# Last expert pair: context rows finished by PE accumulation with an identity matmul of the residual, ScalarE evacuation, and new completion counts for the output blocks

A Trainium2 kernel in raw Bass, reviewed for correctness before it was run.

## The reference

~~~python
import jax, jax.numpy as jnp
from jax import lax
import numpy as np
D_MODEL = 2048
BATCH = 1
SEQ = 128
DEPTH = 1
DEC_BATCH = 1
DEC_SEQ = 256
PAST_LEN = 128
GRID_W = 64
HEAD_DIM = 128
D_MIX = D_MODEL
D_ATTN = D_MIX // 2
D_CONV = D_MIX - D_ATTN
N_HEADS = D_ATTN // HEAD_DIM
N_KV_HEADS = 2
GQA_GROUP = N_HEADS // N_KV_HEADS
D_KV = N_KV_HEADS * HEAD_DIM
CONV_WIDTH = 3
N_EXPERTS = 16
EC_CAPACITY_FACTOR = 2
D_FF_EXPERT = D_MODEL // 2
Q_BLOCK = 128
ROPE_THETA = 10000.0
RMS_EPS = 1e-6
D_IN_PROJ = D_ATTN + 2 * D_KV + 3 * D_CONV
N_MOD = 6
kernel_name = "hybrid_attn_shortconv_ec_moe_dit_step"
def rms_norm(x, g):
    xf = x.astype(jnp.float32)
    y = xf * lax.rsqrt(jnp.mean(xf * xf, axis=-1, keepdims=True) + RMS_EPS)
    return (y * g.astype(jnp.float32)).astype(x.dtype)
def ada_modulation(cond, w_ada, b_ada):
    m = jax.nn.silu(cond) @ w_ada + b_ada
    return [p[:, None, :] for p in jnp.split(m, N_MOD, axis=-1)]
def axial_rope(x, rows):
    t = jnp.arange(rows * GRID_W)
    row = (t // GRID_W).astype(jnp.float32)
    col = (t % GRID_W).astype(jnp.float32)
    half = HEAD_DIM // 2
    inv_freq = ROPE_THETA ** (-jnp.arange(0, half, 2, dtype=jnp.float32) / half)
    def rotate(xa, pos):
        ang = pos[:, None] * inv_freq[None, :]
        cos = jnp.cos(ang)[None, :, None, :]
        sin = jnp.sin(ang)[None, :, None, :]
        x1, x2 = jnp.split(xa, 2, axis=-1)
        return jnp.concatenate([x1 * cos - x2 * sin, x1 * sin + x2 * cos], axis=-1)
    xf = x.astype(jnp.float32)
    out = jnp.concatenate([rotate(xf[..., :half], row), rotate(xf[..., half:], col)], axis=-1)
    return out.astype(x.dtype)
def block_attention(q, k, v):
    B, T = q.shape[0], q.shape[1]
    nb = T // Q_BLOCK
    qb = q.reshape(B, nb, Q_BLOCK, N_KV_HEADS, GQA_GROUP, HEAD_DIM).transpose(1, 0, 2, 3, 4, 5)
    scale = HEAD_DIM ** -0.5
    def one_block(qblk):
        s = jnp.einsum('bqkgd,bskd->bkgqs', qblk, k).astype(jnp.float32) * scale
        p = jax.nn.softmax(s, axis=-1).astype(v.dtype)
        return jnp.einsum('bkgqs,bskd->bqkgd', p, v)
    o = lax.map(one_block, qb)
    return o.transpose(1, 0, 2, 3, 4, 5).reshape(B, T, D_ATTN)
def short_conv(u, w):
    up = jnp.pad(u, ((0, 0), (1, 1), (0, 0)))
    return up[:, :-2] * w[0] + up[:, 1:-1] * w[1] + up[:, 2:] * w[2]
def ec_moe(h, w_router, w_gate, w_up, w_down):
    B, T, D = h.shape
    cap = EC_CAPACITY_FACTOR * T // N_EXPERTS
    logits = jnp.einsum('btd,de->bte', h, w_router).astype(jnp.float32)
    aff = jax.nn.softmax(logits, axis=-1)
    gate, idx = lax.top_k(jnp.swapaxes(aff, 1, 2), cap)
    xs = jax.vmap(lambda hb, ib: hb[ib])(h, idx)
    a = jnp.einsum('becd,edf->becf', xs, w_gate)
    u = jnp.einsum('becd,edf->becf', xs, w_up)
    y = jnp.einsum('becf,efd->becd', jax.nn.silu(a) * u, w_down)
    y = y * gate[..., None].astype(y.dtype)
    return jax.vmap(lambda ib, yb: jnp.zeros((T, D), yb.dtype).at[ib.reshape(-1)].add(yb.reshape(-1, D)))(idx, y)
def trunk_layer(x, cond, ctx_kv, rows, w_ada, b_ada, g_norm1, w_in, g_q, g_k, conv_w,
                g_attn_out, g_conv_out, w_out, g_norm2, w_router, w_gate, w_up, w_down):
    B, T, _ = x.shape
    sh1, sc1, g1, sh2, sc2, g2 = ada_modulation(cond, w_ada, b_ada)
    h = rms_norm(x, g_norm1) * (1 + sc1) + sh1
    proj = h @ w_in
    q, k, v, bg, cg, u = jnp.split(
        proj, [D_ATTN, D_ATTN + D_KV, D_ATTN + 2 * D_KV, D_ATTN + 2 * D_KV + D_CONV,
               D_ATTN + 2 * D_KV + 2 * D_CONV], axis=-1)
    q = rms_norm(q.reshape(B, T, N_HEADS, HEAD_DIM), g_q)
    k = rms_norm(k.reshape(B, T, N_KV_HEADS, HEAD_DIM), g_k)
    v = v.reshape(B, T, N_KV_HEADS, HEAD_DIM)
    if ctx_kv is None:
        attn = block_attention(q, k, v)
    else:
        q = axial_rope(q, rows)
        k = axial_rope(k, rows)
        k_ctx, v_ctx = ctx_kv
        attn = block_attention(q, jnp.concatenate([k_ctx, k], axis=1),
                               jnp.concatenate([v_ctx, v], axis=1))
    conv_out = bg * short_conv(cg * u, conv_w)
    mixed = jnp.concatenate([rms_norm(attn, g_attn_out), rms_norm(conv_out, g_conv_out)], axis=-1)
    x = x + g1 * (mixed @ w_out)
    h2 = rms_norm(x, g_norm2) * (1 + sc2) + sh2
    x = x + g2 * ec_moe(h2, w_router, w_gate, w_up, w_down)
    return x, k, v
def setup_inputs(seed: int = 0) -> dict:
    key = jax.random.key(seed)
    ks = jax.random.split(key, 24)
    f32 = jnp.float32
    nrm = lambda k, shape, s: jax.random.normal(k, shape, f32) * s
    d_in_s = D_MODEL ** -0.5
    return {
        "x_prompt": nrm(ks[0], (BATCH, SEQ, D_MODEL), 1.0),
        "x_sample": nrm(ks[1], (DEC_BATCH, DEC_SEQ, D_MODEL), 1.0),
        "cache_k": nrm(ks[2], (DEC_BATCH, DEPTH, PAST_LEN, N_KV_HEADS, HEAD_DIM), 1.0),
        "cache_v": nrm(ks[3], (DEC_BATCH, DEPTH, PAST_LEN, N_KV_HEADS, HEAD_DIM), 1.0),
        "c": nrm(ks[4], (DEC_BATCH, D_MODEL), 1.0),
        "c_ctx": nrm(ks[5], (D_MODEL,), 1.0),
        "w_ada": nrm(ks[6], (DEPTH, D_MODEL, N_MOD * D_MODEL), 0.5 * d_in_s),
        "b_ada": nrm(ks[7], (DEPTH, N_MOD * D_MODEL), 0.02),
        "g_norm1": 1.0 + nrm(ks[8], (DEPTH, D_MODEL), 0.02),
        "w_in": nrm(ks[9], (DEPTH, D_MODEL, D_IN_PROJ), d_in_s),
        "g_q": 1.0 + nrm(ks[10], (DEPTH, HEAD_DIM), 0.02),
        "g_k": 1.0 + nrm(ks[11], (DEPTH, HEAD_DIM), 0.02),
        "conv_w": nrm(ks[12], (DEPTH, CONV_WIDTH, D_CONV), CONV_WIDTH ** -0.5),
        "g_attn_out": 1.0 + nrm(ks[13], (DEPTH, D_ATTN), 0.02),
        "g_conv_out": 1.0 + nrm(ks[14], (DEPTH, D_CONV), 0.02),
        "w_out": nrm(ks[15], (DEPTH, D_MIX, D_MODEL), D_MIX ** -0.5),
        "g_norm2": 1.0 + nrm(ks[16], (DEPTH, D_MODEL), 0.02),
        "w_router": nrm(ks[17], (DEPTH, D_MODEL, N_EXPERTS), d_in_s),
        "w_gate": nrm(ks[18], (DEPTH, N_EXPERTS, D_MODEL, D_FF_EXPERT), d_in_s),
        "w_up": nrm(ks[19], (DEPTH, N_EXPERTS, D_MODEL, D_FF_EXPERT), d_in_s),
        "w_down": nrm(ks[20], (DEPTH, N_EXPERTS, D_FF_EXPERT, D_MODEL), D_FF_EXPERT ** -0.5),
    }
def reference(x_prompt, x_sample, cache_k, cache_v, c, c_ctx, w_ada, b_ada, g_norm1, w_in,
              g_q, g_k, conv_w, g_attn_out, g_conv_out, w_out, g_norm2, w_router, w_gate,
              w_up, w_down):
    rows = x_sample.shape[1] // GRID_W
    y_prompt = x_prompt
    y_sample = x_sample
    new_k = []
    new_v = []
    for l in range(DEPTH):
        params = (w_ada[l], b_ada[l], g_norm1[l], w_in[l], g_q[l], g_k[l], conv_w[l],
                  g_attn_out[l], g_conv_out[l], w_out[l], g_norm2[l], w_router[l],
                  w_gate[l], w_up[l], w_down[l])
        y_prompt, k_ctx, v_ctx = trunk_layer(y_prompt, c_ctx[None, :], None, 0, *params)
        new_k.append(k_ctx)
        new_v.append(v_ctx)
        y_sample, _, _ = trunk_layer(y_sample, c, (cache_k[:, l], cache_v[:, l]), rows, *params)
    state_k = jnp.stack(new_k, axis=1)
    state_v = jnp.stack(new_v, axis=1)
    return (y_prompt, y_sample, state_k, state_v)
_drawn_inputs = setup_inputs
def setup_inputs(seed=0):
    import zlib
    import numpy as np
    out = dict(_drawn_inputs(seed))
    spreads = {}
    factors = {'g_norm1': 2.997, 'g_q': 8.0, 'g_attn_out': 8.0, 'g_conv_out': 8.0, 'g_norm2': 8.0}
    for name, (base, spread) in spreads.items():
        noise = np.random.default_rng([zlib.crc32(name.encode()), seed]).standard_normal(out[name].shape)
        drawn = base * np.exp(spread * noise) if base else spread * noise
        out[name] = __import__('jax').numpy.asarray(drawn.astype(out[name].dtype))
    for name, factor in factors.items():
        out[name] = (out[name] * factor).astype(out[name].dtype)
    return out
~~~

## The kernel before

This version passed the check below.

Parts that the change does not touch are left out, as marked.

~~~python
from contextlib import ExitStack
import numpy as np
import concourse.bass as bass
from concourse import mybir
F32 = mybir.dt.float32
F32R = mybir.dt.float32r
ALU = mybir.AluOpType
ACT = mybir.ActivationFunctionType
AX_X = mybir.AxisListType.X
P = 128
D = 2048
KC = D // P
T_CTX, T_LAT = 128, 256
T = T_CTX + T_LAT
NT = T // P
HD = 128
NH, NKV = 8, 2
GROUP = NH // NKV
D_ATTN = NH * HD
D_CONV = D - D_ATTN
AC = D_ATTN // P
CCH = D_CONV // P
D_KV = NKV * HD
N_MOD = 6
NE = 16
FF = D // 2
FC = FF // P
CAP_CTX, CAP_LAT = 2 * T_CTX // NE, 2 * T_LAT // NE
CAP = CAP_CTX + CAP_LAT
PAIRS = NE // 2
ES = 64
PW = 2 * ES
assert CAP <= ES
GRID_W = 64
EPS = 1e-6
SCALE = HD ** -0.5
SLOT = 4096
BLK = 512
UC = 256
UNIT = 8 * UC
RAW = 3
PARTS = 2
BANK = 512
COLS = [(0, T_CTX), (T_CTX, T)]
STREAM = [2, 4, 5]
HERE = 1
EVENT_SETS = [[(m, k) for k in range(first, min(first + 2, KC + 1 if m < N_MOD - 1 else HERE))]
              for m in STREAM for first in range(0, KC + 1 if m < N_MOD - 1 else HERE, 2)]
SETS_Q = [(14, 2)]
SETS_KV = [(1, 3), (3, 2)]
SETS_CONV = {s: 3 + n for n, s in enumerate([0, 1, 3, 4, 6, 7, 9, 10, 12, 13, 15, 16, 17, 18, 19, 21])}
ORDER = [2, 4, 3, 5]
CONV_ADDS = [1, 2, 3, 4, 6, 8, 9, 10, 11, 13, 14, 15, 16, 17, 18, 19]
CONV_SUMS = 20
X_PARTS = 6
X_PART = KC * T // X_PARTS
ADDED = range(HERE, KC)
EARLY_ADDS = {21: 2, 22: 2}
EARLY = 4
X_EARLY, X_LATE_AT = 2, 30
ADDS_AT = {s: 2 for s in (2, 4, 5, 6, 7, 8, 9, 10, 11, 12, 13)} | {3: 1, 14: 3}
ADA_USES = 2 * KC + HERE + 1
BLOCKS = [(0, 768), (768, 768), (1536, 512)]
A_BUFS, B_BUFS = 8, 9
SPARED = [35, 36]
PIECES = [(0, (k,)) for k in range(KC)] + [(1, (k,)) for k in range(KC)] + [(2, (2 * n, 2 * n + 1)) for n in range(KC // 2)]
PIECE_ENDS = [KC, 2 * KC, 2 * KC + KC // 2]
PIECE_SEM = [k % A_BUFS for k in range(KC)] + [k % B_BUFS for k in range(KC)] + 2 * [7, 8, 0, 1]
PIECE_FREE = [max(k - A_BUFS + 1, 0) for k in range(KC)] + [9, 10, 11, 12, 13, 14, 15, 16, 16] + [KC + k - B_BUFS + 1 for k in range(B_BUFS, KC)] + \
    [24, 25, 26, 28] + [33, 34, 35, 0]
START_LOADS = [*range(12), "u0", *range(12, 19), "u1", *range(19, 24), "u2", *range(24, 28), "u3", *range(28, 34), "u4", 34, 35, "u5", 36, 37, "u6", 38, 39, "u7"]
PIECES_AT = {(0, 2): [16, 17], (1, 2): [18, 19, 20], (2, 2): [21, 22], (3, 2): [23, 24, 25], (4, 2): [26, 27, 28, 29], (5, 0): [30, 31],
             (6, 2): [32, 33], (7, 2): [34], (9, 2): [37], (10, 2): [38, 39]}
TURN_AT = {(5, 1, 0): 1, (11, 0, 1): 2}
U_Q = 8
IDLE_FROM, IDLE_PIECE, IDLE_H = 8, 5, 12
ATT = 2
CTX_UNITS = NH // 2
ATT_UNITS = CTX_UNITS + NH
ATT_END = ATT + 6 + ATT_UNITS - 1
C_ID, C_ROPE, C_IOTA = 0, P, P + 256
C_OFF = C_IOTA + ES
C_ALL = C_OFF + 1
V_C, V_CTX, V_G1, V_G2, V_GA, V_GC, V_TAP = 0, 16, 32, 48, 64, 72, 80
V_ALL = V_TAP + 3 * CCH
MATS = [("g", 0), ("u", 0), ("g", 1), ("d", 0), ("u", 1), ("d", 1)]
PER_PAIR = 2 * len(MATS)
RING = 8
WIDE = RING // 2
LAST = PER_PAIR * (PAIRS - 1)
FIRST_BANKS = [1, 2, 5, 6]
LAST_MATS = [("g", 0), ("u", 0), ("g", 1), ("u", 1)]
FULL = 3
TAIL = [(0, 512), (512, 512), (1024, 512), (1536, 256), (1792, 256)]
TAIL_BANKS = [2, 3, 6, 1, 4]
SENDS = [5, 7, 0, 2, 5, 7, 0, 3, 2, 5, 7, 0, 6, 3, 2]
RES_BANKS = [1, 5, 6, 7]
ROW_SENDS = [(c, t) for c in (0, 2, 1, 3) for t in range(NT)]
ROW_BANKS = [4, 5, 6, 7, 4, 5, 6, 7, 4, 5, 7, 0]
ROWS_LATE = 9
TAIL_ORDER = [("d", 0), ("d", 1), ("s", 0), ("d", 2), ("s", 1), ("d", 3), ("s", 2), ("d", 4), ("s", 3), ("s", 4)]
WIDE_AT = [4, 0, 2, 6]
FIRST_AT = {27: 4, 28: 5}
FIRST_LOADS = [0, 1, 7, 2, 3, 6]
HALF_FIRST = WIDE
ROWS_BANKS = [7, 1, 2, 5, 6]
def build(nc, x_prompt, x_sample, cache_k, cache_v, c, c_ctx, w_ada, b_ada, g_norm1, w_in, g_q, g_k, conv_w,
          g_attn_out, g_conv_out, w_out, g_norm2, w_router, w_gate, w_up, w_down, consts,
          y_prompt, y_sample, state_k, state_v):
    with ExitStack() as ctx:
        def sb(name, shape):
            return ctx.enter_context(nc.sbuf_tensor(name, shape, F32))
        def sem(name):
            return ctx.enter_context(nc.semaphore(name))
        def here():
            return -(-nc.sbuf_base // 32) * 32
        ring_at = here()
        ring = sb("ring", [P, RING, SLOT])
        res = sb("res", [P, KC * T])
        hid_at = here()
        hid = sb("hid", [P, KC * T])
        mix_at = here()
        mix = sb("mix", [P, KC * T])
        def parts_at(name, n, at):
            return nc.alloc_sbuf_tensor_at(name, [P, n], F32R, offset=at)
        raw = ring[:, 0:2, :].rearrange("p s n -> p (s n)")[:, 0:RAW * UNIT]
        w_parts = parts_at("w_parts", PARTS * 2 * UNIT, ring_at + 4 * RAW * UNIT)
        h_parts = parts_at("h_parts", 2 * KC * T, ring_at + 4 * 4 * SLOT)
        attn_parts = parts_at("attn_parts", 2 * AC * T, hid_at)
        conv_parts = parts_at("conv_parts", 2 * CCH * T, mix_at)
        hp = h_parts[:, :].rearrange("p (a k t) -> p a k t", a=2, t=T)
        ap = attn_parts[:, :].rearrange("p (a k t) -> p a k t", a=2, t=T)
# ... lines 133 to 142 left out
        h2_rows = x_rows
        y_rows = x_rows
        xhatT = mixT
        q_rows = mix[:, AC * T:AC * T + NT * D_ATTN].rearrange("p (n d) -> p n d", n=NT)
# ... lines 147 to 169 left out
        LO_EARLY = (cu_at - AC * T) // T
# ... lines 171 to 174 left out
        ssum = [late[:, 2 * T:3 * T], late[:, 3 * T:4 * T]]
        mod_rows = [late[:, 4 * T:4 * T + BANK]]
        start_rows = hid[:, cu_at + T:cu_at + T + BANK]
        b_width, c_size = BLOCKS[1][1] * 2, 2 * BLOCKS[2][1] * 2
        own = BLOCKS[1][0] // P * T
# ... lines 180 to 189 left out
        spared_sums = [hid[:, 2 * D // 2:3 * D // 2], hid[:, 3 * D // 2:4 * D // 2]]
        ada_buf = [ring[:, 7, 0:D], ring[:, 7, D:2 * D]]
        added_up = [ring[:, 6, 0:D], ring[:, 6, D:2 * D]]
        added_up_3 = [res[:, 0:D], res[:, D:2 * D]]
        early_up = [res[:, D:2 * D], res[:, 2 * D:3 * D]]
        chunk_3 = res[:, 2 * D:3 * D]
        x_copy = nc.dram_tensor("x_copy", (X_PARTS, P, X_PART), F32).ap()
        sq2, ssum2 = sq, ssum[0]
        ident = sb("ident", [P, P])
        iota_off = sb("iota", [P, ES + 1])
        iota, rank_off = iota_off[:, 0:ES], iota_off[:, ES:ES + 1]
        add_rows_of = sb("add_rows_of", [P, 33])
        early = sb("early", [P, 32 * KC + KC * NE + P + 256])
        cond = early[:, 0:32 * KC].rearrange("p (k n) -> p k n", k=KC)
        wr = early[:, 32 * KC:32 * KC + KC * NE].rearrange("p (k e) -> p k e", k=KC)
        ones = early[:, 32 * KC + KC * NE:32 * KC + KC * NE + P]
        rope = early[:, 32 * KC + KC * NE + P:]
        pick = early[:, 0:6 * ES]
        actT1 = early[:, 0:BANK]
        give = early[:, BANK:BANK + 9 * ES].rearrange("p (t s) -> p t s", t=NT)
        wr_gain = [rope, ssum[1][:, 0:KC * NE]]
        wr_gain3 = [w.rearrange("p (k e) -> p k e", k=KC) for w in wr_gain]
        shift_prod = mod_rows[0][:, 0:KC * NE]
        shift_sum = mod_rows[0][:, KC * NE:KC * NE + NT * NE].rearrange("p (t e) -> p t e", t=NT)
        vecT = sb("vecT", [P, V_ALL])
# ... lines 215 to 221 left out
        def moe_piece(n):
            moe_at[0] += n
            assert moe_at[0] <= KC * T
            return hid[:, moe_at[0] - n:moe_at[0]]
        xs = moe_piece(KC * PW).rearrange("p (k s) -> p k s", k=KC)
        act = moe_piece(BANK)
        actT = moe_piece(BANK)
        rt_at = moe_at[0]
        y_all = moe_piece(4 * BANK)
        y_sb = [y_all[:, 0:2 * BANK], y_all[:, 2 * BANK:]]
        give_at = hid_at + 4 * moe_at[0]
        giveT = [moe_piece(T), moe_piece(T)]
        slotP, affP = moe_piece(6 * PAIRS), moe_piece(6 * PAIRS)
        g2_cols = res[:, 0:KC * PW].rearrange("p (k s) -> p k s", k=KC)
        g2_slots = res[:, KC * PW:KC * PW + D]
        pickT = [parts_at(f"pickT{n}", T, give_at + 4 * n * T) for n in range(2)]
        y_hi = parts_at("y_hi", 4 * BLK, hid_at - 4 * 4 * BLK)
        y_lo = parts_at("y_lo", 4 * BLK, give_at - 4 * 4 * BLK)
        slot_aff, slot_aff_last = stat[:, 24:26], stat[:, 26:27]
        def row_block(tile, c):
            o = c % 2 * 2 * BLK + c // 2 * BLK
            return tile[:, o:o + BLK]
        rt = hid[:, rt_at:rt_at + 4 * BANK]
        lg_parts = rt[:, 0:T]
        RT = 64
        aff2 = rt[:, T:T + 2 * RT].rearrange("p (h e) -> p h e", h=2)
        work, mask, rank = (rt[0:RT, T + 2 * RT + n * T_LAT:T + 2 * RT + (n + 1) * T_LAT] for n in range(3))
        small_at = T + 2 * RT + 3 * T_LAT
        lg = rt[:, small_at:small_at + NT * NE].rearrange("p (n e) -> p n e", n=NT)
        r_small = rt[:, small_at + 64:small_at + 80]
        top8 = rt[0:RT, small_at + 96:small_at + 104]
        rstd2 = stat[:, 20:20 + NT]
        psum = ctx.enter_context(nc.psum_tensor("psum", [P, 8, BANK], F32))
# ... lines 255 to 268 left out
        moe_landed = [sem(f"moe_landed{n}") for n in range(WIDE)]
        tail_landed = [sem(f"tail_landed{n}") for n in range(len(TAIL))]
        full_landed = [sem(f"full_landed{n}") for n in range(2 * FULL)]
        moe_used, half_used, up_half_used = sem("moe_used"), sem("half_used"), sem("up_half_used")
# ... lines 273 to 291 left out
        aff_turned, rank_ready, rank_turned = sem("aff_turned"), sem("rank_ready"), sem("rank_turned")
        rows_turned, rows_out = sem("rows_turned"), sem("rows_out")
        first_gathered, first_xs = sem("first_gathered"), sem("first_xs")
        first_used, first_landed = sem("first_used"), sem("first_landed")
        pick_ready, gathered, xs_ready, xs_scaled = sem("pick_ready"), sem("gathered"), sem("xs_ready"), sem("xs_scaled")
        give_ready, give_turned, giveT_ready = sem("give_ready"), sem("give_turned"), sem("giveT_ready")
        sil_ready, act_ready, act_turned, actT_ready = sem("sil_ready"), sem("act_ready"), sem("act_turned"), sem("actT_ready")
        y_out, y_last, sent, added = sem("y_out"), sem("y_last"), sem("sent"), sem("added")
        last_out = sem("last_out")
        res_turned, res_out, g2_set, g2_turned, g2_out = sem("res_turned"), sem("res_out"), sem("g2_set"), sem("g2_turned"), sem("g2_out")
        y_hi_ready, y_lo_ready = sem("y_hi_ready"), sem("y_lo_ready")
        tail_y, tail_hi = sem("tail_y"), sem("tail_hi")
        y_scaled, row_sent, row_added = sem("y_scaled"), sem("row_sent"), sem("row_added")
        dve_chain = sem("dve_chain")
        state_out, y_stored = sem("state_out"), sem("y_stored")
        ada_rows = w_ada[0]
        in_rows = w_in[0].rearrange("(k p) n -> p k n", p=P)
        out_rows = w_out[0].rearrange("(k p) n -> p k n", p=P)
        gate_rows = w_gate.rearrange("a e d f -> (a e d) f")
        up_rows = w_up.rearrange("a e d f -> (a e d) f")
        down_rows = w_down.rearrange("a e f d -> (a e f) d")
        o_b = D_ATTN + 2 * D_KV
        o_c, o_u = o_b + D_CONV, o_b + 2 * D_CONV
        U_QKV = 2 * o_b // UC
        U_CONV = 2 * 3 * D_CONV // UC
        U_OUT = 2 * D // UC
        U_ALL = U_QKV + U_CONV + U_OUT
        OUT_UNITS = [(0, 0), (1, 0), (0, 1), (1, 1)] + [(b, half) for b in range(2, U_OUT // 2) for half in range(2)]
        DRAINED = [[], [], [0], [1, 2], [3]] + [[s - 1] for s in range(5, U_OUT + 1)]
        def full_rows(n, e):
            return ring[:, WIDE_AT[n] + e, :].rearrange("p (j n) -> p j n", j=2)
        def tail_slot(b, e):
            first, width = TAIL[b]
            at = 4 * first + 2 * width * e
            flat = ring[:, WIDE_AT[FULL]:WIDE_AT[FULL] + 2, :].rearrange("p s n -> p (s n)")
# ... lines 327 to 336 left out
        def _(sp):
# ... lines 338 to 340 left out
            def piece_load(n):
# ... lines 342 to 345 left out
                if n - 4 in SPARED:
                    sp.wait_ge(spared_added, 4 * (SPARED.index(n - 4) + 1))
                if b < 2:
                    src = ada_rows[ks[0] * P:(ks[0] + 1) * P, 0:2 * D].rearrange("p (m n) -> p m n", m=2)[:, :, col:col + width]
# ... lines 350 to 382 left out
            def perm_move(m):
                sp.wait_ge(mod_rows_out, ORDER.index(m) + 1)
                for j in range(4):
                    for n in range(2):
# ... lines 387 to 440 left out
            def tail_load(b, e):
                col, width = TAIL[b]
                sp.dma_start(tail_slot(b, e), down_pairs(e, 1, 1)[:, :, col:col + width]).then_inc(tail_landed[b], 16)
            for slot in FIRST_LOADS:
# ... lines 445 to 469 left out
            for j in range(HALF_FIRST, PER_PAIR):
                sp.wait_ge(moe_used, j + 1)
                expert_load((j + WIDE) // PER_PAIR, (j + WIDE) % PER_PAIR)
            with sp.Fori(1, PAIRS - 1) as i:
                for j in range(PER_PAIR):
                    sp.wait_ge(moe_used, PER_PAIR * i + (j + 1))
                    expert_load(i + (j + WIDE) // PER_PAIR, (j + WIDE) % PER_PAIR)
            for j in range(WIDE):
                sp.wait_ge(moe_used, LAST + j + 1)
                expert_load(PAIRS - 1, j + WIDE, mats=LAST_MATS)
            for n in range(FULL):
                sp.wait_ge(moe_used, LAST + WIDE + n + 1)
                for jj in range(2):
                    for e in range(2):
                        full_load(n, jj, e)
            sp.wait_ge(moe_used, LAST + WIDE + FULL + 1)
            for b in range(len(TAIL)):
                for e in range(2):
                    tail_load(b, e)
            for b, (col, width) in enumerate(TAIL):
                cols = slice(col, col + width)
                sp.wait_ge(last_out, NT * b + 1)
                sp.dma_start(y_prompt[0, :, cols], y_rows[:, 0, cols]).then_inc(y_stored, 16)
                sp.wait_ge(last_out, NT * (b + 1))
                sp.dma_start(y_sample[0, :, cols].rearrange("(n p) d -> p n d", p=P), y_rows[:, 1:NT, cols]).then_inc(y_stored, 16)
            sp.wait_ge(y_stored, 16 * 2 * len(TAIL))
        @block.gpsimd
        def _(pool):
            nc.gpsimd.memset(ones, 1.0).then_inc(ada_free, 1)
            nc.gpsimd.memset(cond, 0.0).then_inc(ada_free, 1)
            nc.gpsimd.memset(add_rows_of[:, 0:1], 0.0).then_inc(ones_set, 1)
            nc.gpsimd.memset(add_rows_of[:, 1:2], 1.0).then_inc(ones_set, 1)
            nc.gpsimd.memset(add_rows_of[:, 2:33], 0.0).then_inc(ones_set, 1)
            pool.wait_ge(w_used, PIECE_ENDS[-1] - len(SPARED) + 1)
            def ada_load(m, k, j, added=False):
                if added:
                    pool.wait_ge(add_done, 2 * (k - 2 - ADDED[0]) + 2)
                else:
                    pool.wait_ge(ada_free, k + (KC * STREAM.index(m) + 1))
                pool.dma_start(ada_buf[j], ada_rows[bass.ds(k * P, P), m * D:(m + 1) * D]).then_inc(ada_landed[j], 16)
            for m in STREAM[:-1]:
# ... lines 511 to 518 left out
        def _(pe):
            def mm(out, lhsT, rhs, start, stop):
                return nc.tensor.matmul(out, lhsT, rhs, start=start, stop=stop, skip_group_check=True)
            pe.wait_ge(ident_in, 16)
            def turn_groups(groups, src, banks, done, free):
                for g in groups:
                    free(g)
                    for j in range(4):
                        last = nc.tensor.transpose(banks[g % len(banks)][:, j * P:(j + 1) * P], src(g, j), ident[:, :])
                    last.then_inc(done, 1)
            def x_free(g):
# ... lines 530 to 535 left out
            pe.wait_ge(small_in, 16 * 10)
            nc.tensor.transpose(bank[1][:, 0:V_ALL], vec_rows, ident[0:V_ALL, 0:V_ALL])
            nc.tensor.transpose(bank[2][:, 0:N_MOD * KC], bias_rows, ident[0:N_MOD * KC, 0:N_MOD * KC]).then_inc(vec_turned, 1)
            def ada(out, k, weights, first):
                for j in range(4):
                    last = mm(out[32 * j:32 * j + 32, :], cond[:, k, :], weights[:, j * BLK:(j + 1) * BLK], first, k == KC - 1)
                return last
            def turn_mod(out, rows):
                for j in range(4):
                    last = nc.tensor.transpose(out[:, j * P:(j + 1) * P], rows[:, j * P:(j + 1) * P], ident[:, :])
                last.then_inc(mod_turned, 1)
            pe.wait_ge(cond_ready, 1)
# ... lines 548 to 571 left out
            for n in range(PIECE_ENDS[0]):
# ... lines 573 to 575 left out
                if n == KC // 2 - 1:
                    pe.wait_ge(ada_free, 2)
                    pe.wait_ge(sq_added, KC)
                    mm(bank[3][:, 0:T], ones, ssum1, True, True).then_inc(sums_done, 1)
            turn_start(0)
            idle_work(IDLE_H)
# ... lines 582 to 597 left out
            THREE = ((0, 0), (0, 1), (1, 0))
# ... lines 599 to 705 left out
            for s in range(U_CONV):
# ... lines 707 to 723 left out
                if s == CONV_SUMS + 1:
                    pe.wait_ge(mod_rows_out, ORDER.index(3) + 1)
                    turn_mod(bank[7], mod_rows[0])
                if 0 <= s - ATT < NT:
# ... lines 728 to 734 left out
                if s == ATT_END:
                    pe.wait_ge(osq_added, ATT_UNITS)
                    mm(bank[3][:, 0:T], ones, ssum[0], True, True).then_inc(sums_done, 1)
            def mixed(hh, k):
                return ap[:, hh, k, :] if k < AC else cp[:, hh, k - AC, :]
            def mix_wait(k):
                pe.wait_ge(mix_ready, k + 1)
            for n in range(4):
# ... lines 743 to 745 left out
                for j in range(2):
# ... lines 747 to 753 left out
                    if n == 0 and j == 0:
                        pe.wait_ge(csq_added, CCH)
                        mm(bank[4][:, 0:T], ones, ssum[1], True, True).then_inc(sums_done, 1)
            def out_half(b, half):
                u = U_QKV + U_CONV + 2 * b + half
# ... lines 759 to 833 left out
            def send_chunk(k, b):
                n, o = k // 4 % 2, k // 8 * BLK + k % 4 * P
                mm(bank[b][:, 0:T], y_sb[n][:, o:o + P], giveT[n], True, True).then_inc(sent, 1)
            def up_or_gate(slot, what, e, part, sub, gate_bank, at, kks=range(4)):
                for kk in (4 * sub + n for n in kks):
# ... lines 839 to 863 left out
            def down_tail(b):
# ... lines 865 to 870 left out
                return last
            def turn_act(i, e, wait=True):
                pe.wait_ge(act_ready, 2 * i + (e + 1))
                for j in range(4):
# ... lines 875 to 884 left out
            def send_rows(sends):
                for n in sends:
                    c, t = ROW_SENDS[n]
                    pe.wait_ge(y_lo_ready, 4)
                    if ROW_BANKS[n] in ROW_BANKS[:n]:
                        pe.wait_ge(row_added, n - ROW_BANKS[:n][::-1].index(ROW_BANKS[n]))
                    rows = pickT[c % 2][:, t * P:(t + 1) * P]
                    mm(bank[ROW_BANKS[n]][:, :], rows, row_block(y_hi, c), True, False)
                    mm(bank[ROW_BANKS[n]][:, :], rows, row_block(y_lo, c), False, True).then_inc(row_sent, 1)
            def landed(i, q):
                pe.wait_ge(moe_landed[q % WIDE], 48 * i + 16 * (q // WIDE + 4))
# ... lines 896 to 901 left out
            def first_quarters():
                gather_rows(bank[4], 0, range(2)).then_inc(first_gathered, 1)
                gather_rows(bank[1], 0, range(2, 4)).then_inc(gathered, 1)
                for q in range(WIDE):
# ... lines 906 to 917 left out
                    up_or_gate(WIDE_AT[q], "u", 0, q // 2, q % 2, 3, 1, range(2, 4)).then_inc(moe_used, 1)
            def round_of(i, first=False, last_pair=False, turns_res=False):
                mats = LAST_MATS if last_pair else MATS
                if first:
# ... lines 922 to 925 left out
                for q in range(WIDE if first else 0, 2 * len(mats)):
# ... lines 927 to 954 left out
                    if first and q == WIDE + 1:
                        turn_mod(bank[5], y_all)
                    if q == 3 and not last_pair:
                        pe.wait_ge(y_out, 2 * i)
# ... lines 959 to 980 left out
                    if last_pair and q == 5:
                        pe.wait_ge(row_added, ROWS_LATE)
                        turn_act(i, 0, wait=False)
                    if last_pair and q == 7:
                        send_rows(range(ROWS_LATE, ROWS_LATE + 1))
                        pe.wait_ge(actT_ready, 2 * i + 1)
                        turn_act(i, 1, wait=False)
                        send_rows(range(ROWS_LATE + 1, len(ROW_SENDS)))
                        pe.wait_ge(actT_ready, 2 * i + 2)
                        pe.wait_ge(giveT_ready, 2 * i + 1)
            def send_last(b):
                first, width = TAIL[b]
                pe.wait_ge(y_last, b + 1)
                for t in range(NT):
                    n = NT * b + t
                    if SENDS[n] in SENDS[:n]:
                        pe.wait_ge(last_out, n - SENDS[:n][::-1].index(SENDS[n]))
                    elif b == 0:
                        pe.wait_ge(row_added, len(ROW_SENDS))
                    out, rows = bank[SENDS[n]][:, 0:width], pickT[0][:, t * P:(t + 1) * P]
                    mm(out, rows, y_hi[:, first:first + width], True, False)
                    mm(out, rows, y_lo[:, first:first + width], False, True).then_inc(sent, 1)
            pe.wait_ge(rows_out, 12)
            pe.wait_ge(pick_ready, 1)
            round_of(0, first=True)
            with pe.Fori(1, PAIRS - 2) as i:
                round_of(i)
            round_of(PAIRS - 2, turns_res=True)
            round_of(PAIRS - 1, last_pair=True)
            for n in range(FULL):
                down_full(n)
            for what, b in TAIL_ORDER:
                if what == "s":
                    send_last(b)
# ... lines 1015 to 1017 left out
        def _(act_e):
            a = act_e
            def copy(out, in_):
                return nc.scalar.activation(out, in_, ACT.Copy)
            a.dma_start(ident[:, :], consts[:, C_ID:C_ID + P]).then_inc(ident_in, 16)
            for src, row, n in ((c, V_C, 16), (c_ctx.rearrange("(a d) -> a d", a=1), V_CTX, 16), (g_norm1, V_G1, 16),
                                (g_norm2, V_G2, 16), (g_attn_out, V_GA, AC), (g_conv_out, V_GC, CCH)):
# ... lines 1025 to 1088 left out
            for n in range(2 * NT):
                if n < 2 * NT - 1:
                    a.wait_ge(qkv_acc, n + 1)
                else:
                    a.wait_ge(unit_used, U_Q)
                copy(q_rows[:, n // 2, n % 2 * BLK:(n % 2 + 1) * BLK], bank[1 + n][:, :]).then_inc(qkv_out, 1)
            for u in range(U_Q, U_QKV):
                hi_part(u + 1)
# ... lines 1097 to 1200 left out
            def silu(i, e, first):
# ... lines 1202 to 1206 left out
                nc.scalar.activation(act.rearrange("p (a b) -> p a b", a=4), bank[3 if first and e == 0 else 0][:, :].rearrange("p (b a) -> p a b", a=4),
                                     ACT.Silu).then_inc(sil_ready, 1)
            def rows_copy(i, e, weighted=False):
                a.wait_ge(moe_used, PER_PAIR * i + (8 + 4 * e))
                for half in range(2):
# ... lines 1212 to 1215 left out
            def res_rows(groups):
                for g in groups:
                    a.wait_ge(res_turned, g + 1)
                    copy(y_rows[:, g % NT, g // NT * BLK:(g // NT + 1) * BLK], bank[RES_BANKS[g % len(RES_BANKS)]][:, :]).then_inc(res_out, 1)
            def round_of(i, first=False, turns_res=False):
                silu(i, 0, first)
                if not turns_res:
# ... lines 1223 to 1229 left out
                rows_copy(i, 1, turns_res)
            round_of(0, first=True)
            with a.Fori(1, PAIRS - 2) as i:
                round_of(i)
            round_of(PAIRS - 2, turns_res=True)
            res_rows(range(4, 12))
            silu(PAIRS - 1, 0, False)
            for g in range(4):
                a.wait_ge(g2_turned, g + 1)
                copy(g2_slots[:, g * BLK:(g + 1) * BLK], bank[4 + g][:, :]).then_inc(g2_out, 1)
            for n in range(4):
                a.wait_ge(y_scaled, n + 1)
                copy(row_block(y_hi, n), row_block(y_all, n)).then_inc(y_hi_ready, 1)
            silu(PAIRS - 1, 1, False)
            for b, (first, width) in enumerate(TAIL):
                a.wait_ge(tail_y, b + 1)
                copy(y_hi[:, first:first + width], y_all[:, first:first + width]).then_inc(tail_hi, 1)
        @block.vector
        def _(v):
            ch = Chain(v, dve_chain)
            tt, ts, stt = nc.vector.tensor_tensor, nc.vector.tensor_scalar, nc.vector.scalar_tensor_tensor
            copy = nc.vector.tensor_copy
            for g in range(0, 12, 2):
                v.wait_ge(x_turned, g + 1)
                t, kk = g // 4, g % 4 * 4
                copy(xT[:, kk:kk + 4, t * P:(t + 1) * P], bank[4 + g % 4][:, :].rearrange("p (j t) -> p j t", j=4))\
                    .then_inc(x_out_dve, 1)
            v.wait_ge(vec_turned, 1)
            copy(vecT[:, :], bank[1][:, 0:V_ALL])
# ... lines 1259 to 1282 left out
            def lo_part(u):
                v.wait_ge(hi_ready, u + 1)
                tt(w_part(u, 1), raw_unit(u), w_part(u, 0).bitcast(F32), ALU.subtract).then_inc(lo_ready, 1)
            def mod_out(m):
                done = ORDER.index(m) + 1
                v.wait_ge(mod_turned, done)
                src = bank[{3: 7, 5: 5}.get(m, 0)][:, :].rearrange("p (c j n) -> p j c n", c=4, j=4)
# ... lines 1290 to 1303 left out
            def h_block(b, first, more):
# ... lines 1305 to 1318 left out
                for k in range(first_k, end_k, 2):
                    if k + 2 < end_k:
                        h_even(k + 2)
                    for kk in (k, k + 1):
                        v.wait_ge(h_hi, kk + 1)
                        tt(hp[:, 1, kk, :], xhatT[:, kk, :], hp[:, 0, kk, :].bitcast(F32), ALU.subtract).then_inc(h_parts_ready, 1)
                    if k == first:
                        lo_part(more)
# ... lines 1327 to 1381 left out
            def after_events(place):
                for m, k in EVENT_SETS[place]:
                    if k == KC - 1:
                        v.wait_ge(ada_free, 2 + KC * (STREAM.index(m) + 1))
                        copy(mod_rows[0], bank[0][:, :]).then_inc(mod_rows_out, 1)
                    if k == KC:
# ... lines 1388 to 1455 left out
            def mix_lo(k):
                v.wait_ge(mix_hi, k + 1)
                parts, n = (ap, k) if k < AC else (cp, k - AC)
                tt(parts[:, 1, n, :], mixT[:, k, :], parts[:, 0, n, :].bitcast(F32), ALU.subtract).then_inc(mix_ready, 1)
            def attn_norm(chunks):
                for k in chunks:
# ... lines 1462 to 1615 left out
            ch.link(nc.vector.tensor_reduce(r_small[:, 0:3], lg, AX_X, ALU.max))
            tt(lg, lg, r_small[:, 0:3].unsqueeze(2).to_broadcast(by_token), ALU.subtract).then_inc(shifted, 1)
            v.wait_ge(exp2_done, 1)
            ch.link(nc.vector.tensor_reduce(r_small[:, 3:6], lg, AX_X, ALU.add))
# ... lines 1620 to 1641 left out
            slots = bank[2][:, 0:2 * RT].rearrange("p (h e) -> p h e", h=2)
            def make(i, first=False):
                if first:
                    by_set = pick.rearrange("p (t e s) -> p t e s", t=NT, e=2)
# ... lines 1646 to 1699 left out
            def weights_by_slot(i, n, out):
                v.wait_ge(give_turned, 2 * i + (n + 1))
                nc.vector.tensor_reduce(out, bank[2 + n][:, 0:T], AX_X, ALU.add)
                ts(pickT[n][:, :], bank[2 + n][:, 0:T], 0.0, None, ALU.is_gt).then_inc(giveT_ready, 1)
            def round_of(i, first=False, by_slot=False):
                for e in range(2):
                    product(i, e, 4 if e == 0 else 10)
                    if e == 0:
                        if not first:
                            for k in range(KC):
                                v.wait_ge(sent, 16 * i + (k - 15))
                                add(k, 4 + k % 4)
                        if by_slot:
# ... lines 1713 to 1724 left out
            v.wait_ge(rows_out, 12)
            make(0, first=True)
            first_rows(bank[4], range(2), first_gathered).then_inc(first_xs, 1)
            first_rows(bank[1], range(2, 4), gathered).then_inc(xs_ready, 1)
            ch.link(from_tiles(slotP, slots))
            v.wait_ge(ada_free, 2 + ADA_USES)
            copy(y_all[:, 0:BANK], bank[0][:, :]).then_inc(mod_rows_out, 1)
            xs_out(0, range(1, 4))
            round_of(0, first=True)
            with v.Fori(1, PAIRS - 2) as i:
                round_of(i)
            round_of(PAIRS - 2, by_slot=True)
            v.wait_ge(res_turned, 12)
            by_set = g2_cols.rearrange("p k (e s) -> p k e s", e=2)
            for n, (lo, hi) in enumerate(((0, CAP_CTX), (CAP_CTX, ES))):
                last = copy(by_set[:, :, :, lo:hi], mod3[:, 5 * KC:6 * KC, n].unsqueeze(2).unsqueeze(3).to_broadcast([P, KC, 2, hi - lo]))
            last.then_inc(g2_set, 1)
            v.wait_ge(y_out, 2 * PAIRS - 2)
            for c in range(4):
                v.wait_ge(g2_out, c + 1)
                rows = row_block(y_all, c)
                tt(rows, rows, g2_slots[:, c * BLK:(c + 1) * BLK], ALU.mult).then_inc(y_scaled, 1)
            for c in range(4):
                v.wait_ge(y_hi_ready, c + 1)
                tt(row_block(y_lo, c), row_block(y_all, c), row_block(y_hi, c).bitcast(F32), ALU.subtract).then_inc(y_lo_ready, 1)
            def add_rows(sends):
                for n in sends:
                    c, t = ROW_SENDS[n]
                    v.wait_ge(row_sent, n + 1)
                    rows = y_rows[:, t, c * BLK:(c + 1) * BLK]
                    tt(rows, bank[ROW_BANKS[n]][:, :], rows, ALU.add).then_inc(row_added, 1)
            v.wait_ge(res_out, 12)
            add_rows(range(0, ROWS_LATE))
            product(PAIRS - 1, 0, 4)
            weights_by_slot(PAIRS - 1, 0, slot_aff_last)
            v.wait_ge(act_turned, 2 * PAIRS - 1)
            copy(actT, bank[4][:, :]).then_inc(actT_ready, 1)
            product(PAIRS - 1, 1, 8)
            v.wait_ge(act_turned, 2 * PAIRS)
            copy(actT1, bank[4][:, :]).then_inc(actT_ready, 1)
            add_rows(range(ROWS_LATE, len(ROW_SENDS)))
            def y_scale(b):
                first, width = TAIL[b]
                v.wait_ge(moe_used, LAST + 2 * len(LAST_MATS) + b + 1)
                cols = slice(first, first + width)
                stt(y_all[:, cols], bank[TAIL_BANKS[b]][:, 0:width], slot_aff_last, g2_slots[:, cols], ALU.mult, ALU.mult).then_inc(tail_y, 1)
            def y_rest(b):
                first, width = TAIL[b]
                v.wait_ge(tail_hi, b + 1)
                cols = slice(first, first + width)
                tt(y_lo[:, cols], y_all[:, cols], y_hi[:, cols].bitcast(F32), ALU.subtract).then_inc(y_last, 1)
            def result(b, tiles):
                first, width = TAIL[b]
                for t in tiles:
                    v.wait_ge(sent, 16 * (PAIRS - 2) + NT * b + t + 1)
                    rows = y_rows[:, t, first:first + width]
                    tt(rows, bank[SENDS[NT * b + t]][:, 0:width], rows, ALU.add).then_inc(last_out, 1)
            for b in range(len(TAIL)):
                y_scale(b)
                if b:
                    result(b - 1, range(0, 1))
                y_rest(b)
                if b:
                    result(b - 1, range(1, NT))
            result(len(TAIL) - 1, range(NT))
def constants():
    out = np.zeros((P, C_ALL), np.float32)
    out[:, C_ID:C_ID + P] = np.eye(P, dtype=np.float32)
    half = HD // 2
    inv = (np.float32(10000.0) ** (-np.arange(0, half, 2, dtype=np.float32) / np.float32(half))).astype(np.float32)
    pos = np.arange(T_LAT)
    ang = np.concatenate([(pos // GRID_W).astype(np.float32)[:, None] * inv,
                          (pos % GRID_W).astype(np.float32)[:, None] * inv], axis=1)
    for n in range(T_LAT // P):
        rows = ang[n * P:(n + 1) * P]
        o = C_ROPE + n * P
        out[:, o:o + 64] = np.cos(rows)
# ... lines 1802 to 1805 left out
_INS = ["x_prompt", "x_sample", "cache_k", "cache_v", "c", "c_ctx", "w_ada", "b_ada", "g_norm1", "w_in", "g_q", "g_k",
        "conv_w", "g_attn_out", "g_conv_out", "w_out", "g_norm2", "w_router", "w_gate", "w_up", "w_down"]
_OUTS = [(1, T_CTX, D), (1, T_LAT, D), (1, 1, T_CTX, NKV, HD), (1, 1, T_CTX, NKV, HD)]
def kernel(**inputs):
    import concourse.bacc as bacc
    from concourse.bass_utils import run_bass_kernel_spmd
    nc = bacc.Bacc("TRN2", target_bir_lowering=False, num_devices=1)
    arrays, args = {}, []
    for name in _INS + ["consts"]:
        a = constants() if name == "consts" else np.ascontiguousarray(inputs[name])
        arrays[f"in_{name}"] = a
        args.append(nc.dram_tensor(f"in_{name}", a.shape, mybir.dt.from_np(a.dtype), kind="ExternalInput").ap())
    for i, shape in enumerate(_OUTS):
        args.append(nc.dram_tensor(f"out_{i}", shape, F32, kind="ExternalOutput").ap())
# ... lines 1820 to 1823 left out
~~~

## The change

The tail of the kernel is bound by VectorE, which adds every result tile to its residual row. For the context tile the residual is now split into two float32r parts, `kept_hi` and `kept_lo`, and TensorE adds them through an identity matmul into the bank that receives the expert output. ScalarE then only copies that bank to `y_rows` and counts it in `ctx_out`, while VectorE keeps the two latent tiles. The last block also skips the hi/lo split and sends `y_all` with one fp32 matmul, which shortens the final chain.

~~~diff
--- before.py
+++ after.py
@@ -115,8 +115,9 @@
         def here():
             return -(-nc.sbuf_base // 32) * 32
         ring_at = here()
         ring = sb("ring", [P, RING, SLOT])
+        res_at = here()
         res = sb("res", [P, KC * T])
         hid_at = here()
         hid = sb("hid", [P, KC * T])
         mix_at = here()
@@ -198,8 +199,9 @@
         ident = sb("ident", [P, P])
         iota_off = sb("iota", [P, ES + 1])
         iota, rank_off = iota_off[:, 0:ES], iota_off[:, ES:ES + 1]
         add_rows_of = sb("add_rows_of", [P, 33])
+        early_at = here()
         early = sb("early", [P, 32 * KC + KC * NE + P + 256])
         cond = early[:, 0:32 * KC].rearrange("p (k n) -> p k n", k=KC)
         wr = early[:, 32 * KC:32 * KC + KC * NE].rearrange("p (k e) -> p k e", k=KC)
         ones = early[:, 32 * KC + KC * NE:32 * KC + KC * NE + P]
@@ -237,8 +239,11 @@
         pickT = [parts_at(f"pickT{n}", T, give_at + 4 * n * T) for n in range(2)]
         y_hi = parts_at("y_hi", 4 * BLK, hid_at - 4 * 4 * BLK)
         y_lo = parts_at("y_lo", 4 * BLK, give_at - 4 * 4 * BLK)
         slot_aff, slot_aff_last = stat[:, 24:26], stat[:, 26:27]
+        kept_hi = parts_at("kept_hi", D, res_at)
+        kept_lo = parts_at("kept_lo", D, res_at + 4 * (KC * PW + D))
+        ident_r = parts_at("ident_r", P, early_at + 4 * BANK)
         def row_block(tile, c):
             o = c % 2 * 2 * BLK + c // 2 * BLK
             return tile[:, o:o + BLK]
         rt = hid[:, rt_at:rt_at + 4 * BANK]
@@ -300,8 +305,9 @@
         last_out = sem("last_out")
         res_turned, res_out, g2_set, g2_turned, g2_out = sem("res_turned"), sem("res_out"), sem("g2_set"), sem("g2_turned"), sem("g2_out")
         y_hi_ready, y_lo_ready = sem("y_hi_ready"), sem("y_lo_ready")
         tail_y, tail_hi = sem("tail_y"), sem("tail_hi")
+        kept, kept_parts, ctx_out = sem("kept"), sem("kept_parts"), sem("ctx_out")
         y_scaled, row_sent, row_added = sem("y_scaled"), sem("row_sent"), sem("row_added")
         dve_chain = sem("dve_chain")
         state_out, y_stored = sem("state_out"), sem("y_stored")
         ada_rows = w_ada[0]
@@ -487,11 +493,11 @@
                 for e in range(2):
                     tail_load(b, e)
             for b, (col, width) in enumerate(TAIL):
                 cols = slice(col, col + width)
-                sp.wait_ge(last_out, NT * b + 1)
+                sp.wait_ge(ctx_out, b + 1)
                 sp.dma_start(y_prompt[0, :, cols], y_rows[:, 0, cols]).then_inc(y_stored, 16)
-                sp.wait_ge(last_out, NT * (b + 1))
+                sp.wait_ge(last_out, (NT - 1) * (b + 1))
                 sp.dma_start(y_sample[0, :, cols].rearrange("(n p) d -> p n d", p=P), y_rows[:, 1:NT, cols]).then_inc(y_stored, 16)
             sp.wait_ge(y_stored, 16 * 2 * len(TAIL))
         @block.gpsimd
         def _(pool):
@@ -989,18 +995,31 @@
                         pe.wait_ge(actT_ready, 2 * i + 2)
                         pe.wait_ge(giveT_ready, 2 * i + 1)
             def send_last(b):
                 first, width = TAIL[b]
-                pe.wait_ge(y_last, b + 1)
+                cols = slice(first, first + width)
                 for t in range(NT):
                     n = NT * b + t
                     if SENDS[n] in SENDS[:n]:
-                        pe.wait_ge(last_out, n - SENDS[:n][::-1].index(SENDS[n]))
+                        old = n - 1 - SENDS[:n][::-1].index(SENDS[n])
+                        if old % NT == 0:
+                            pe.wait_ge(ctx_out, old // NT + 1)
+                        else:
+                            pe.wait_ge(last_out, (NT - 1) * (old // NT) + old % NT)
                     elif b == 0:
                         pe.wait_ge(row_added, len(ROW_SENDS))
                     out, rows = bank[SENDS[n]][:, 0:width], pickT[0][:, t * P:(t + 1) * P]
-                    mm(out, rows, y_hi[:, first:first + width], True, False)
-                    mm(out, rows, y_lo[:, first:first + width], False, True).then_inc(sent, 1)
+                    if t == 0:
+                        pe.wait_ge(kept_parts, 4)
+                        mm(out, ident_r[:, :], kept_hi[:, cols], True, False)
+                        mm(out, ident_r[:, :], kept_lo[:, cols], False, False)
+                    if b == len(TAIL) - 1:
+                        pe.wait_ge(tail_y, b + 1)
+                        mm(out, rows.bitcast(F32), y_all[:, cols], t > 0, True).then_inc(sent, 1)
+                    else:
+                        pe.wait_ge(y_last, b + 1)
+                        mm(out, rows, y_hi[:, cols], t > 0, False)
+                        mm(out, rows, y_lo[:, cols], False, True).then_inc(sent, 1)
             pe.wait_ge(rows_out, 12)
             pe.wait_ge(pick_ready, 1)
             round_of(0, first=True)
             with pe.Fori(1, PAIRS - 2) as i:
@@ -1240,11 +1259,23 @@
             for n in range(4):
                 a.wait_ge(y_scaled, n + 1)
                 copy(row_block(y_hi, n), row_block(y_all, n)).then_inc(y_hi_ready, 1)
             silu(PAIRS - 1, 1, False)
+            for n in range(0, len(ROW_SENDS), NT):
+                cols = slice(ROW_SENDS[n][0] * BLK, (ROW_SENDS[n][0] + 1) * BLK)
+                a.wait_ge(row_added, n + 1)
+                copy(kept_hi[:, cols], y_rows[:, 0, cols]).then_inc(kept, 1)
+            def ctx_result(b):
+                first, width = TAIL[b]
+                a.wait_ge(sent, 16 * (PAIRS - 2) + NT * b + 1)
+                copy(y_rows[:, 0, first:first + width], bank[SENDS[NT * b]][:, 0:width]).then_inc(ctx_out, 1)
             for b, (first, width) in enumerate(TAIL):
-                a.wait_ge(tail_y, b + 1)
-                copy(y_hi[:, first:first + width], y_all[:, first:first + width]).then_inc(tail_hi, 1)
+                if b < len(TAIL) - 1:
+                    a.wait_ge(tail_y, b + 1)
+                    copy(y_hi[:, first:first + width], y_all[:, first:first + width]).then_inc(tail_hi, 1)
+                if b:
+                    ctx_result(b - 1)
+            ctx_result(len(TAIL) - 1)
         @block.vector
         def _(v):
             ch = Chain(v, dve_chain)
             tt, ts, stt = nc.vector.tensor_tensor, nc.vector.tensor_scalar, nc.vector.scalar_tensor_tensor
@@ -1758,12 +1789,17 @@
             product(PAIRS - 1, 0, 4)
             weights_by_slot(PAIRS - 1, 0, slot_aff_last)
             v.wait_ge(act_turned, 2 * PAIRS - 1)
             copy(actT, bank[4][:, :]).then_inc(actT_ready, 1)
+            copy(ident_r[:, :], ident[:, :])
             product(PAIRS - 1, 1, 8)
             v.wait_ge(act_turned, 2 * PAIRS)
             copy(actT1, bank[4][:, :]).then_inc(actT_ready, 1)
             add_rows(range(ROWS_LATE, len(ROW_SENDS)))
+            for n in range(0, len(ROW_SENDS), NT):
+                cols = slice(ROW_SENDS[n][0] * BLK, (ROW_SENDS[n][0] + 1) * BLK)
+                v.wait_ge(kept, n // NT + 1)
+                tt(kept_lo[:, cols], y_rows[:, 0, cols], kept_hi[:, cols].bitcast(F32), ALU.subtract).then_inc(kept_parts, 1)
             def y_scale(b):
                 first, width = TAIL[b]
                 v.wait_ge(moe_used, LAST + 2 * len(LAST_MATS) + b + 1)
                 cols = slice(first, first + width)
@@ -1781,13 +1817,14 @@
                     tt(rows, bank[SENDS[NT * b + t]][:, 0:width], rows, ALU.add).then_inc(last_out, 1)
             for b in range(len(TAIL)):
                 y_scale(b)
                 if b:
-                    result(b - 1, range(0, 1))
-                y_rest(b)
+                    result(b - 1, range(1, 2))
+                if b < len(TAIL) - 1:
+                    y_rest(b)
                 if b:
-                    result(b - 1, range(1, NT))
-            result(len(TAIL) - 1, range(NT))
+                    result(b - 1, range(2, NT))
+            result(len(TAIL) - 1, range(1, NT))
 def constants():
     out = np.zeros((P, C_ALL), np.float32)
     out[:, C_ID:C_ID + P] = np.eye(P, dtype=np.float32)
     half = HD // 2
~~~

## The check

The check is the build for the chip, then a run in the instruction-level simulator with its race detector on. The run must end, and the outputs must be finite and agree with the reference within bounds. The ways it can end:

A. it passes
B. a data race: two accesses to the same memory (SBUF, PSUM or DRAM) that nothing orders, a PSUM bank conflict among them
C. a semaphore race: a wait that different increments can meet, or an increment or clear that is not ordered with a wait and can change what the wait sees
D. deadlock or hang: instructions wait on each other for ever, whether the build finds the cycle, the simulator stops, or the run times out
E. NaN or inf turns up in an output or on the way
F. wrong values: finite, but they differ from the reference by more than the check allows
G. a read of memory that was never written or still holds another tile's data, or an access out of bounds
H. the build refuses the kernel: no space, an operand or instruction that the hardware rules do not allow, or a check of the builder such as low-precision accumulation
I. the chip stops the program with an error

## The review, before the run

**Address map (riskiest).** Three new tensors lie over old memory.

- `res` holds `KC * T` = 6144 floats. `g2_cols` takes 0–2047 (`KC * PW` = 2048) and `g2_slots` takes 2048–4095.
- `kept_hi` sits at `res_at`, over `g2_cols`. PE's last read of `g2_cols` is signalled by `g2_turned`. ScalarE waits for all four of those before the `kept_hi` copies, so this is safe.
- `kept_lo` sits at `res_at + 4 * (KC * PW + D)`, which is floats 4096–6143 of `res`.
- The existing `y_hi = parts_at("y_hi", 4 * BLK, hid_at - 4 * 4 * BLK)` starts 8192 bytes below `hid_at`. `hid` follows `res` directly (24576 bytes, a multiple of 32), so `y_hi` is also floats 4096–6143. `kept_lo` and `y_hi` are the same bytes, column for column.

**Who touches those bytes.**

- The older `y_hi` contents are read by `send_rows`. VectorE writes `kept_lo` only after `add_rows` has waited for `row_sent` 12, so that reuse is ordered.
- VectorE runs `y_scale(0)` next and raises `tail_y`.
- ScalarE waits only `a.wait_ge(tail_y, b + 1)` and then runs `copy(y_hi[:, first:first + width], ...)`. For b = 0 that overwrites `kept_lo[:, 0:512]`.
- PE reads `kept_lo[:, cols]` in `send_last(b)` at t = 0. Its new wait there is `pe.wait_ge(kept_parts, 4)`. The `y_last` wait now comes after this read.
- ScalarE never waits for PE's read of the same block. PE has no wait on `tail_hi` or `y_last` for block b ahead of the read.

Blocks 0 to 3 are all exposed; block 4 writes no `y_hi`. In `TAIL_ORDER`, `("d", 1)` stands between `("d", 0)` and `("s", 0)`, so ScalarE has a whole `down_tail` in which to overwrite block 0 first. The identity matmul would then add `y_hi` by slot number in place of the small residual remainder, giving wrong context rows. The detector should object to the unordered PE read and ScalarE write before any comparison.

**ident_r.** It covers `early[:, 512:640]`, the start of `give`. VectorE writes it after `weights_by_slot(PAIRS - 1, 0, ...)` has waited for `give_turned`. Only `pickT[0]` is used in the tail. If the omitted lines turned a second `give` view for the last pair, that would be a further hazard; the shown waits suggest one. `actT1` ends at 512, so it does not overlap. PE's read follows `kept_parts`, which later VectorE instructions raise.

**kept_hi and kept_lo production.** ScalarE waits for `row_added` n + 1 at n = 0, 3, 6, 9, the t = 0 entries of `ROW_SENDS`. VectorE waits for `kept` 1 to 4 in the same order. `kept_parts` reaches 4. The overwrite of `y_rows[:, 0]` in `ctx_result` follows `sent`, which follows `kept_parts`. Safe.

**Counts.** `last_out` now gets 2 per block and `ctx_out` gets 1. SP waits `(NT - 1) * (b + 1)` and `b + 1`; both match. In `send_last`, `old` is the index of the previous user of the bank. t = 0 maps to `ctx_out` and t = 1, 2 map to `2 * (old // 3) + old % 3`; the first matches the ScalarE order and the second the VectorE order.

**Banks.** Moving the `y_last` wait lets n = 3 write bank 2 earlier, but `y_last` 1 was already waited for in block 0, after `y_scale(0)` read bank 2. n = 12 on bank 6 is covered by `y_last` 3 in the same way.

**Progress.** `kept_parts` does not depend on any tail send. ScalarE copies block b's `y_hi` before it waits on block b − 1's send. No cycle.

**Accumulation and numerics.** At t = 0 the first identity matmul starts the group and the later ones do not: their start is False or `t > 0`, which is False. For t = 1, 2 the start is True. The last block's fp32 product reads `y_all`, which shares bytes with `y_lo`; `y_rest(4)` is skipped, so it still holds the full value. A hi/lo split with a 1.0 identity is accurate enough.

The place that deserves the least trust is the placement of `kept_lo` on `y_hi`.

A 4%, B 84%, C 1%, D 1%, E 1%, F 7%, G 1%, H 1%, I 0%.

Forecast: B.

## The result

The version failed with a data race.

~~~text
RaceCondition: Single-core race (core 0)
WRITE(y_hi_55) without proper synchronization with prior op READ(kept_lo_58) which is PE instruction #5261, but this WRITE is only synchronized with PE instructions through #5255.
Prior Instruction I-5398 :  PE Matmult out=[dt.float32@psum_set+2560:[[4096, 128], [1, 512]]] in=[dt.float32r@kept_lo_58_set:[[2048, 128], [1, 512]], dt.float32r@ident_r_59_set:[[128, 128], [1, 128]]] start_tensor_calc=False stop_tensor_calc=False tile_size=(128, 128) tile_position=(0, 0) 
Current Instruction I-6184 : ACT Activation wait:S[tail_y]>=1 out=[dt.float32r@y_hi_55_set:[[2048, 128], [1, 512]]] in=[dt.float32@hid_set+3072:[[6144, 128], [1, 512]], 0, 1, 0] func=ActivationFunctionType.Copy  update:S[tail_hi]++1
~~~

## The repair

A later version passed the same check. Against the failing version:

~~~diff
--- before.py
+++ after.py
@@ -235,19 +235,19 @@
         giveT = [moe_piece(T), moe_piece(T)]
         slotP, affP = moe_piece(6 * PAIRS), moe_piece(6 * PAIRS)
         g2_cols = res[:, 0:KC * PW].rearrange("p (k s) -> p k s", k=KC)
         g2_slots = res[:, KC * PW:KC * PW + D]
         pickT = [parts_at(f"pickT{n}", T, give_at + 4 * n * T) for n in range(2)]
         y_hi = parts_at("y_hi", 4 * BLK, hid_at - 4 * 4 * BLK)
         y_lo = parts_at("y_lo", 4 * BLK, give_at - 4 * 4 * BLK)
         slot_aff, slot_aff_last = stat[:, 24:26], stat[:, 26:27]
         kept_hi = parts_at("kept_hi", D, res_at)
-        kept_lo = parts_at("kept_lo", D, res_at + 4 * (KC * PW + D))
+        kept_lo = parts_at("kept_lo", D, hid_at)
         ident_r = parts_at("ident_r", P, early_at + 4 * BANK)
         def row_block(tile, c):
             o = c % 2 * 2 * BLK + c // 2 * BLK
             return tile[:, o:o + BLK]
         rt = hid[:, rt_at:rt_at + 4 * BANK]
         lg_parts = rt[:, 0:T]
         RT = 64
         aff2 = rt[:, T:T + 2 * RT].rearrange("p (h e) -> p h e", h=2)
         work, mask, rank = (rt[0:RT, T + 2 * RT + n * T_LAT:T + 2 * RT + (n + 1) * T_LAT] for n in range(3))
~~~

## Why

**The fault.** Two names cover the same bytes.

- `res` holds `KC * T` = 6144 floats, and `hid` follows it directly.
- `y_hi = parts_at("y_hi", 4 * BLK, hid_at - 4 * 4 * BLK)` starts 8192 bytes before `hid_at`. That is floats 4096–6143 of `res`.
- `kept_lo = parts_at("kept_lo", D, res_at + 4 * (KC * PW + D))` starts at float 2048 + 2048 = 4096 and runs for 2048 floats.

They coincide column for column.

In the old version PE used only `y_hi` from this region in the tail, and `y_last` ordered each ScalarE write before PE's read. The change adds a PE read of the same bytes under the other name:

- VectorE writes `kept_lo`, raises `kept_parts` to 4, and then runs `y_scale(0)`, which raises `tail_y`.
- PE passes `pe.wait_ge(kept_parts, 4)` in `send_last(0)` and issues `mm(out, ident_r[:, :], kept_lo[:, cols], False, False)`.
- ScalarE passes `a.wait_ge(tail_y, b + 1)` and writes `y_hi[:, first:first + width]`.

No semaphore joins the last two. `tail_y` says that VectorE has scaled the block. VectorE itself waited on `moe_used`, which covers PE's down products, not the identity matmul.

**Reading the message.**

- The PE output is `psum_set+2560` = 5 × 512, which is bank 5, and `SENDS[0]` is 5. The operands are `kept_lo` from column 0 and `ident_r`, and both flags are False. This is the second identity matmul of block 0.
- The ScalarE instruction waits `S[tail_y]>=1` and writes 512 columns of `y_hi` from `hid_set+3072`. This is the `y_hi` copy for b = 0.
- The write was known to follow PE only through #5255, and the read is #5261.

The message names the read as the prior access. The opposite order is equally allowed by the code, and then PE would add the scaled expert output, by slot, in place of the residual's small remainder. The same pairing exists for blocks 1 to 3. Block 4 has no `y_hi` copy. Only the block 0 pair is reported.

**The repair.** One line changes: `kept_lo` moves to `hid_at`. The message places `y_all` at float 3072 of `hid`. Counting back 512 for `actT`, 512 for `act` and 2048 for `xs` puts `xs` at floats 0–2047. The new `kept_lo` therefore covers exactly `xs`. It touches neither `y_hi` (in `res`) nor `y_all`/`y_lo` (floats 3072–5119 of `hid`).

This cures the fault, because the two accesses no longer share a byte. Nothing was done merely to quiet the detector.

The new place must be dead by then. `kept_lo` is written after `add_rows` has waited for the last `row_sent`, which PE raises near the end of the last pair's gate and up work. The exact last read of `xs` lies in lines left out, but the repaired version passed the same check with its race detector on.

The counts of `ctx_out`, `last_out` and `tail_y`, the `ident_r` placement, the reordered waits in `send_last` and the fp32 product of the last block are unchanged by the repair, which passed, so none of them caused this failure by itself.

**Not settled.** Which PE instruction #5255 is cannot be counted out, because `down_tail` is partly left out. Whether the failing version's values would have been wrong was not run to a comparison.

## On a chip

Yes, it could do harm: if ScalarE's copy lands before PE reads the block, the identity matmul adds expert output to the context rows in place of the residual remainder, with nothing in the code to stop it. This rests on the code and on the Trainium skill's page "Trainium Architecture — The Big Picture", which says that the engines run independently and that unsynchronised access to the same memory is a real hazard. No chip run is shown, so how often the harmful order would occur is not known.

## The review in hindsight

The forecast and the cause were both right. The deciding step was turning the two offsets into float ranges of `res` and finding "`kept_lo` and `y_hi` are the same bytes, column for column", then asking what ScalarE waits for before its copy and finding only `tail_y`.

One step was too strong: "ScalarE has a whole `down_tail` in which to overwrite block 0 first." It took the ScalarE write to be early, although the review itself had listed `y_scale(0)` after the `kept_lo` writes in VectorE's order. VectorE raises the fourth `kept_parts` before it runs `y_scale(0)`, so PE can be released before `tail_y` is raised at all. The message names PE's read as the prior access. The race did not depend on this step, but the predicted wrong values for block 0 did.

## What to carry to other kernels

When a change puts a new tensor at a hand-computed offset, convert that offset and every other `parts_at` or view in the region to one unit, including those addressed backwards from a neighbour such as `hid_at - ...`. For each overlap, find the semaphore that carries the reader's completion to the next writer. A wait that orders the producers of two values does not order a read of one against the overwrite by the other.
